# A change to a kernel

A Trainium2 kernel in raw Bass. Each change is traced through the code before it is run; then its result is given, and at the end why.

## The inputs

From the reference program:

~~~python
D_MODEL = 1024
BATCH = 1
SEQ = 512
DEPTH = 1
HG_HEADS = 8
HG_DK = 128
HG_DV = D_MODEL // HG_HEADS
HG_CHUNK = 64
RET_HEADS = 8
RET_DV = D_MODEL // RET_HEADS
RET_DK = RET_DV // 2
RET_CHUNK = 128
ROPE_BASE = 10000.0
EPS = 1e-6
HG_Q = HG_HEADS * HG_DK
HG_V = HG_HEADS * HG_DV
RET_Q = RET_HEADS * RET_DK
RET_V = RET_HEADS * RET_DV
SPLITS = [HG_Q, HG_Q, HG_V, HG_V, RET_Q, RET_Q, RET_V, RET_V, D_MODEL, D_MODEL]
D_IN = sum(SPLITS)
DEPTH_2 = 2
N_A_LAYERS = DEPTH_2 // 2
N_B_LAYERS = DEPTH_2 - N_A_LAYERS
CONV_WIDTH = 31
HEAD_DIM = 64
N_HEADS = D_MODEL // HEAD_DIM
N_KV_HEADS = N_HEADS // 4
GROUP = N_HEADS // N_KV_HEADS
WINDOW = 128
BLOCK = 128
N_BUCKETS = 32
MAX_DISTANCE = 128
D_FF = -(-8 * D_MODEL // (3 * 256)) * 256
NEG_INF = -1e30
_drawn_inputs = setup_inputs
def setup_inputs(seed=0):
    out = dict(first_inputs(seed))
    for name, value in second_inputs(seed + 1).items():
        if name != "x":
            out[name + "_2"] = value
    return out
def setup_inputs(seed=0):
    import zlib
    import numpy as np
    out = dict(_drawn_inputs(seed))
    spreads = {}
    factors = {'norm_g': 3.268,
     'b_ada': 3.12,
     'hg_lb_logits': 7.003,
     'hg_norm_g': 8.0,
     'ret_norm_g': 8.0,
     'conv_b_pw1_2': 3.627,
     'conv_ln_b_2': 3.868,
     'norm_kv_2': 4.274,
     'sinks_2': 8.0}
    for name, (base, spread) in spreads.items():
        noise = np.random.default_rng([zlib.crc32(name.encode()), seed]).standard_normal(out[name].shape)
        drawn = base * np.exp(spread * noise) if base else spread * noise
        out[name] = __import__('jax').numpy.asarray(drawn.astype(out[name].dtype))
    for name, factor in factors.items():
        out[name] = (out[name] * factor).astype(out[name].dtype)
    return out
~~~

## The kernel

This version passes the check below. Parts that the changes do not touch are left out, as marked.

~~~python
from contextlib import ExitStack
import numpy as np
import concourse.bass as bass
from concourse import mybir
F32 = mybir.dt.float32
F32R = mybir.dt.float32r
I32 = mybir.dt.int32
ACT = mybir.ActivationFunctionType
ALU = mybir.AluOpType
AX_X = mybir.AxisListType.X
P = 128
T = 512
D = 1024
KC = D // P
NT = T // P
SLOTS = 4
# ... lines 17 to 19 left out
LEVELS = 7
# ... lines 21 to 23 left out
TAPS = 31
PAD = TAPS - 1
FF_CHUNKS = 22
FF_PARTS = (8, 8, 6)
AH = 16
KVH = 4
HD = 64
BAND = 256
# ... lines 32 to 44 stand in the diff
def tap_schedule():
    stop = {c: SHARED_AT if c == SHARED_CHUNK else TAPS for c in DVE_CHUNKS}
    done, bank, last, order, runs, n = {c: 0 for c in DVE_CHUNKS}, {}, {}, [], [], 0
    free = list(TAP_BANKS)
    for upto in range(1, KC + 1):
        left = sum(stop[c] - done[c] for c in DVE_CHUNKS)
        run = []
        for _ in range(TAP_RUNS[upto - 1] if upto < KC else left):
            new = [c for c in DVE_CHUNKS if c < upto and c not in bank and c not in order]
# ... lines 54 to 60 left out
            n += 1
            if done[c] == stop[c]:
                free.append(bank.pop(c))
                order.append(c)
# ... lines 65 to 72 stand in the diff
def phase_starts():
    sizes = [("pairs", PAIRS * PAIR_CHUNKS), ("w_out", KC), ("pw1", 2 * KC), ("pw2", KC)]
    for layer in range(2):
        if layer == 1:
# ... lines 77 to 79 left out
    at, starts = 0, {}
# ... lines 81 to 85 left out
START, QUADS = phase_starts()
VEC = {}
_at = 0
for _name, _n in (("norm_g", KC), ("b_ada", 3 * KC), ("lb0", KC), ("lb1", KC), ("hg_norm_g", KC),
                  ("ret_norm_g", KC), ("norm_mix", 2 * KC), ("norm_ffn", 2 * KC), ("b_pw1", 2 * KC),
                  ("w_dw", TAPS * KC), ("b_dw", KC), ("ln_g", KC), ("ln_b", KC), ("b_pw2", KC),
                  ("norm_kv", KC), ("norm_final", KC), ("final_g", KC), ("c", KC)):
    VEC[_name] = _at
# ... lines 94 to 101 left out
class Steps:
    def __init__(self, eng, sem):
        self.eng, self.sem = eng, sem
# ... lines 105 to 113 left out
        return self.local
    def wait(self, local=None):
        v = self.base + (self.local if local is None else local)
        self.eng.wait_ge(self.sem, v if self.i is None else self.i * self.per + v)
# ... lines 118 to 124 stand in the diff
        def sb(name, shape, dt=F32, where=ctx):
            return where.enter_context(nc.sbuf_tensor(name, shape, dt))
        def sem(name):
            return ctx.enter_context(nc.semaphore(name))
# ... lines 129 to 142 stand in the diff
        ident = sb("ident", [P, P])
        eps_col = sb("eps_col", [P, 1])
        mod = sb("mod", [P, 3 * KC])
        conv_gain = sb("conv_gain", [P, KC])
# ... lines 147 to 150 left out
        hbuf = sb("hbuf", [P, 4, T])
        sink = sb("sink", [P, AH])
        sink_neg = sb("sink_neg", [P, AH])
# ... lines 154 to 158 left out
        first = ExitStack()
# ... lines 160 to 171 left out
        c_wide = sb("c_wide", [P, 2, D], where=ada_mem)
        ada_mem.close()
        mixed = sb("mixed", [P, KC, T], where=first)
        packed = sb("packed", [P, 2, LEVELS, T // 2], where=first)
# ... lines 176 to 184 left out
        unit = sb("unit", [P, 2, T], where=first)
        at_near = sb("at_near", [P, T], where=first)
        at_far = sb("at_far", [P, 6 * P], where=first)
        at_r = sb("at_r", [P, 2, 10 * P], where=first)
# ... lines 189 to 213 stand in the diff
        kT = sb("kT", [P, 2, T], where=attn_mem)
        vtok = sb("vtok", [P, NT, KVH * HD], where=attn_mem)
        qT = sb("qT", [P, 2, T], where=attn_mem)
        scores = sb("scores", [P, 2, NT, BAND], where=attn_mem)
        pT = sb("pT", [P, 2, 2 * NT - 1, P], where=attn_mem)
        attn_mem.close()
        end_mem = ExitStack()
        y = sb("y", [P, KC, T], where=end_mem)
        end_mem.close()
        second.close()
        gps = ctx.enter_context(nc.psum_tensor("gps", [P, SLOTS, T], F32))
        aps = ctx.enter_context(nc.psum_tensor("aps", [P, 4, T], F32))
        shift_at = [aps[:, 1, 0:P], aps[:, 2, 0:P], aps[:, 3, 0:P], gps[:, 3, 0:P]]
        raw_in = [sem(f"raw_in{j}") for j in range(SLOTS)]
        hi_ready = [sem(f"hi_ready{j}") for j in range(SLOTS)]
        lo_ready = [sem(f"lo_ready{j}") for j in range(SLOTS)]
        tile_done = [sem(f"tile_done{j}") for j in range(SLOTS)]
        evicted = [sem(f"evicted{j}") for j in range(SLOTS)]
# ... lines 232 to 236 left out
        tap_added = sem("tap_added")
# ... lines 238 to 277 left out
        m_lo = sem("m_lo")
        rel_full = sem("rel_full")
        rel_copied = sem("rel_copied")
        rel_out = sem("rel_out")
# ... lines 282 to 292 stand in the diff
        conv_sum = sem("conv_sum")
        mean_done = sem("mean_done")
        center_done = sem("center_done")
        s_full = sem("s_full")
# ... lines 297 to 310 left out
        def vcol(name, c=0):
            return vec[:, VEC[name] + c:VEC[name] + c + 1]
# ... lines 313 to 325 left out
        def close(ap, level):
            return ap.rearrange("p (n e h) -> p n e h", e=2, h=(P >> level) // 2)
# ... lines 328 to 346 left out
        def _(sp):
            def load(I, j):
                sp.dma_start(w_raw[:, j, :], weights[bass.ds(I * SLOTS + j, 1)].rearrange("a p c -> p (a c)"))\
                  .then_inc(raw_in[j], 16)
            for c in range(2):
                k = slice(c * KC // 2, (c + 1) * KC // 2)
                sp.dma_start(x0[:, k, :], x_turned.rearrange("(k p) t -> p k t", p=P)[:, k, :]).then_inc(x_in[c], 16)
            for c in range(KC):
                sp.dma_start(ada_w[:, 2 * c:2 * c + 2, :], ada_in[2 * c:2 * c + 2].rearrange("c p k -> p c k"))\
                  .then_inc(ada_loaded[c], 16)
                if c in (2, 4, 6):
                    load(0, c // 2 - 1)
            load(0, 3)
            sp.dma_start(ident[:], ident_in).then_inc(consts_in, 16)
            sp.dma_start(lvl_mask[:], lvl_in.rearrange("p (l c) -> p l c", l=LEVELS)).then_inc(consts_in, 16)
# ... lines 362 to 368 stand in the diff
            for c in range(KC):
                sp.wait_ge(y_ready, c + 1)
                sp.dma_start(outT[c * P:(c + 1) * P, :], y[:, c, :]).then_inc(out_done, 16)
            sp.wait_ge(out_done, 16 * KC)
        @block.gpsimd
        def _(pool):
            TT = nc.gpsimd.tensor_tensor
            for j in range(SLOTS):
                pool.sem_inc(lo_ready[j], 1)
            def w_low(I, j):
                pool.wait_ge(hi_ready[j], I + 1)
                TT(w_lo[:, j, :], w_raw[:, j, :], w_hi[:, j, :].bitcast(F32), ALU.subtract).then_inc(lo_ready[j], 1)
            for c in range(3):
                w_low(0, c)
            with pool.Fori(0, PAIRS) as p:
# ... lines 384 to 386 left out
            for c in range(FIRST_LOW):
                pool.wait_ge(m_hi, c + 1)
                TT(xa_lo[:, c, :], mixed[:, c, :], xa_hi[:, c, :].bitcast(F32), ALU.subtract).then_inc(m_lo, 1)
            w_low(START["w_out"], 3)
            with pool.Fori(START["w_out"] + 1, START["pw1"]) as i:
                for j in range(SLOTS):
# ... lines 393 to 402 stand in the diff
                if i > 1:
                    pool.wait_ge(tap_added, i - 1)
                if c == SHARED_CHUNK and k == SHARED_AT:
                    pool.wait_ge(conv_done, TAPS_END.index(c) + 1)
                TT(conv[:, c, :], conv[:, c, :], products[(i - 1) % len(products)], ALU.add).then_inc(tap_added, 1)
            def taps(first, last):
                for i in range(max(first, 1), last):
                    tap(i)
            pool.wait_ge(both_ready, 1)
            for n in range(3, 2 * KC):
# ... lines 413 to 426 stand in the diff
            TT(total, conv[:, DVE_CHUNKS[0], :], conv[:, POOL_CHUNK, :], ALU.add).then_inc(conv_sum, 1)
            taps(TAPS, len(POOL_TAPS))
            w_low(START["pw2"], 2)
            w_low(START["pw2"], 3)
            with pool.Fori(START["pw2"] + 1, QUADS) as i:
# ... lines 432 to 434 left out
        def _(act):
            own = Steps(act, act_own)
            def w_high(I, j):
                act.wait_ge(raw_in[j], I * 16 + 16)
                act.wait_ge(tile_done[j], I + 1)
                nc.scalar.copy(w_hi[:, j, :], w_raw[:, j, :]).then_inc(hi_ready[j], 1)
            def ahead(I, j):
                if not isinstance(I, int) or I * SLOTS + j + 3 < QUADS * SLOTS:
# ... lines 443 to 448 left out
            def rms_square(n, c, src):
                if c >= 2:
                    act.wait_ge(sum_done, SUMS[n] - KC + c - 1)
                nc.scalar.activation(sq[:, c % 2, :], src, ACT.Square).then_inc(sq_ready, 1)
# ... lines 453 to 456 left out
            def gain_high(dst, c, gain):
                nc.scalar.mul(dst[:, c, :], res[:, c, :], gain(c)).then_inc(xh_ready, 1)
            act.dma_start(vec[:], vec_in).then_inc(vec_loaded, 16)
            act.dma_start(c_wide[:, 0, :], c_in.to_broadcast([P, D])).then_inc(c_loaded, 16)
            nc.scalar.preload_act_table(ACT.Sigmoid)
            act.wait_ge(vec_loaded, 16)
            nc.scalar.activation(c_col[:, 1, :], vec[:, VEC["c"]:VEC["c"] + KC], ACT.Sigmoid).then_inc(c_sig, 1)
# ... lines 464 to 475 left out
            for c in range(KC):
# ... lines 477 to 482 left out
                nc.scalar.activation(xa_hi[:, c, :], hbuf[:, c % 4, :], ACT.Identity, bias=mod[:, c:c + 1]).then_inc(xh_ready, 1)
            with act.Fori(0, PAIRS) as p:
# ... lines 485 to 492 left out
                def decays(e):
# ... lines 494 to 496 left out
                    nc.scalar.activation(hbuf[:, 1, :], cum[:, e, :], ACT.Exp).then_inc(decay_ready, 1)
                def far_scores(e):
                    u = U_LV[e] + 5
                    nc.scalar.copy(at_far[:, 0:3 * P], bank(u)[:, 0:3 * P]).then_inc(taken[u % 4], 1)
                    nc.scalar.copy(at_far[:, 3 * P:], bank(u + 1)[:, 0:3 * P]).then_inc(taken[(u + 1) % 4], 1)
                def head_square(e, r):
                    nc.scalar.activation(hbuf[:, 2 + r, :], bank(U_AV[e][r]), ACT.Square).then_inc(osq_ready, 1)
# ... lines 504 to 515 left out
                for e in range(2):
                    nc.scalar.activation(forget[:, e, :], chunk(e), ACT.Sigmoid).then_inc(evicted[e], 1)
# ... lines 518 to 524 left out
                act.dma_start(gates[:], ret_tab[bass.ds(p, 1)].rearrange("a p n t -> p (a n) t")).then_inc(tabs_in, 16)
                ahead(at(4), 0)
                decays(0)
                def values(c, r):
                    full(at(c + 1), (c + 1) % SLOTS)
                    act.sem_inc(tile_done[c % SLOTS], 1)
                    for n in range(2):
                        b = gps[:, (c + n) % SLOTS, :]
                        nc.scalar.copy(val[:, 2 * n:2 * n + 2, r, :], b.rearrange("p (t v) -> p t v", t=2))\
                          .then_inc(evicted[(c + n) % SLOTS], 1)
                values(4, 0)
                for n in range(2):
                    b = full(at(6 + n), 2 + n)
                    ahead(at(7 + n), (7 + n) % SLOTS)
                    nc.scalar.copy(rqk[:, n, :], b).then_inc(evicted[2 + n], 1)
                    act.wait_ge(evicted[2 + n], at(6 + n) + 2)
# ... lines 541 to 550 left out
                def gate_product(c, e, first):
# ... lines 552 to 557 left out
                    else:
                        act.wait_ge(evicted[(c - 2) % SLOTS], at(c - 2) + 2)
                        nc.scalar.activation(sq[:, e, :], b, ACT.Sigmoid).then_inc(evicted[c % SLOTS], 1)
# ... lines 561 to 579 left out
            act.dma_start(res[:], xT.rearrange("(k p) t -> p k t", p=P)).then_inc(res_in, 16)
            for c in range(KC):
                if c in (0, KC - 1):
                    act.wait_ge(mixed_ready, 2 * PAIRS + (0 if c == 0 else 1))
# ... lines 584 to 591 stand in the diff
                    if c >= first_ahead:
                        ahead(START[phase] + c // SLOTS, c % SLOTS)
                    act.wait_ge(evicted[c % SLOTS], START[phase] + c // SLOTS + 2)
                    if gain is not None:
# ... lines 596 to 599 left out
                    if double is not None:
                        square = nc.scalar.activation(hbuf[:, c % 2, :], res[:, c, :], ACT.Square, scale=double(c))
                    square.then_inc(sq_ready, 1)
            residual("w_out", RMS_FIRST, lambda c: conv_gain[:, c:c + 1], xb_hi, lambda c: vcol("final_g", c))
            act.wait_ge(sum_done, SUMS[RMS_FIRST])
            own.done(nc.scalar.activation(lnv[:], aps[:, 0, :], ACT.Ln, bias=eps_col[:], scale=1.0 / D))
            nc.scalar.activation(rstd[:], lnv[:], ACT.Exp, scale=-0.5)
            nc.scalar.activation(sq[:, 0, :], lnv[:], ACT.Exp, scale=-1.0).then_inc(rstd_ready, 1)
            act.wait_ge(double_ready, 1)
            act.wait_ge(rstd_ready, RMS_FIRST + 1)
            own.done(nc.scalar.activation(lnv[:], sq[:, 1, :], ACT.Ln, bias=eps_col[:], scale=1.0 / D))
# ... lines 611 to 626 stand in the diff
                    src, w = glu[:, c, k:k + T], vcol("w_dw", c + k * KC)
                    if k == 0 or k == SHARED_AT and c == SHARED_CHUNK:
                        act.wait_ge(evicted[2 * (c % 2)], START["pw1"] + c // 2 + 2)
                    if k == 0:
                        nc.scalar.activation(conv[:, c, :], src, ACT.Identity, bias=vcol("b_dw", c), scale=w).then_inc(product, 1)
                    else:
# ... lines 633 to 661 stand in the diff
            def conv_out(m):
# ... lines 663 to 678 stand in the diff
                rms_square(RMS_LN, c, conv[:, c, :])
            rms_finish(RMS_LN, lnv)
            for c in range(KC):
                act.wait_ge(h_ready, KC + c + 1)
                nc.scalar.activation(conv[:, c, :], hbuf[:, c % 4, :], ACT.Silu, bias=vcol("ln_b", c))
                nc.scalar.activation(xa_hi[:, c, :], hbuf[:, c % 4, :], ACT.Silu, bias=vcol("ln_b", c))\
                  .then_inc(xh_ready, 1)
            ffn_gain = lambda layer: lambda c: vcol("norm_ffn", layer * KC + c)
            residual("pw2", RMS_FF0, ffn_gain(0), xb_hi, first_ahead=1)
            rms_finish(RMS_FF0)
            def ffn(layer, hidden, n_next, gain=None, dst=None):
                for part, n in enumerate(FF_PARTS):
                    f0 = layer * FF_CHUNKS + sum(FF_PARTS[:part])
                    with act.Fori(0, n // 2) as i:
                        I = i + START[f"up{layer}{part}"]
                        for m in range(2):
                            ahead(I, 2 * m)
                            act.wait_ge(evicted[2 * m], I + 2)
# ... lines 697 to 699 left out
                            nc.scalar.copy(hidden[:, bass.ds(i * 2 + m, 1), :], hbuf[:, 2 * m:2 * m + 1, :]).then_inc(ff_hi, 1)
# ... lines 701 to 706 left out
            I = START["kv"]
# ... lines 708 to 719 left out
            for t in range(NT):
                ins = nc.scalar.mul(vtok[:, t, :], gps[:, 2 + t // 2, (t % 2) * 2 * P:(t % 2 + 1) * 2 * P], r_col[:, 1, t:t + 1])
                if t % 2:
                    ins.then_inc(evicted[2 + t // 2], 1)
# ... lines 724 to 730 left out
            def attention_high(c):
                act.wait_ge(o_full, c + 1)
                nc.scalar.copy(xb_hi[:, c, :], gps[:, c % SLOTS, :]).then_inc(o_hi, 1)
# ... lines 734 to 757 left out
        def _(dve):
            own = Steps(dve, dve_own)
            TT, TS, STT = nc.vector.tensor_tensor, nc.vector.tensor_scalar, nc.vector.scalar_tensor_tensor
# ... lines 761 to 764 left out
            for j in range(SLOTS):
                dve.sem_inc(evicted[j], 1)
# ... lines 767 to 770 left out
            def x_build(src, gain, hi, lo):
                dve.wait_ge(rstd_ready, RMS_LN + 1)
                def h(c):
                    STT(hbuf[:, c % 4, :], src[:, c, :], gain(c), lnv[:], ALU.mult, ALU.mult).then_inc(h_ready, 1)
                for c in range(3):
                    h(c)
                for c in range(KC):
                    dve.wait_ge(xh_ready, KC * X_PW2 + c + 1)
                    TT(lo[:, c, :], src[:, c, :], hi[:, c, :].bitcast(F32), ALU.subtract).then_inc(x_ready, 1)
                    if c + 3 < KC:
                        h(c + 3)
            def gain_low(b, c, gain, hi, lo):
                dve.wait_ge(xh_ready, KC * b + c + 1)
                STT(lo[:, c, :], res[:, c, :], gain(c), hi[:, c, :].bitcast(F32), ALU.mult, ALU.subtract).then_inc(x_ready, 1)
# ... lines 785 to 793 left out
            TT(lbt[:, 1, :], l1, lbt[:, 2, :], ALU.subtract).then_inc(lb_shift, 1)
# ... lines 795 to 797 left out
            TT(c_col[:, 0, :], vec[:, VEC["c"]:VEC["c"] + KC], c_col[:, 1, :], ALU.mult).then_inc(c_col_ready, 1)
# ... lines 799 to 808 left out
            def scaled_input(c):
# ... lines 810 to 814 left out
                STT(hbuf[:, c % 4, :], x0[:, c, :], mix_gain[:, c:c + 1], rstd[:], ALU.mult, ALU.mult).then_inc(h_ready, 1)
# ... lines 816 to 834 left out
            with dve.Fori(0, PAIRS) as p:
# ... lines 836 to 840 left out
                def was_evicted(c):
                    dve.wait_ge(evicted[c % SLOTS], at(c) + 2)
# ... lines 843 to 847 left out
                def exponents(e):
# ... lines 849 to 852 left out
                    TT(hbuf[:, 0, :].rearrange("p (e a s) -> p e a s", e=2, a=2), view(x, P - 1, [[P + 1, 2], [P, 2], [0, P]]),
                       x.rearrange("p (e a s) -> p e a s", e=2, a=2), ALU.subtract).then_inc(exps_ready, 1)
# ... lines 855 to 910 left out
                def z_gate(c, e, r, gain):
                    dve.wait_ge(gate_sig, p * 4 + (2 * r + e + 1))
                    STT(gates[:, 2 * r + e, :], gps[:, c % SLOTS, :], vdyn(gain, p * 2 + e), sq[:, e, :],
                        ALU.mult, ALU.mult).then_inc(evicted[c % SLOTS], 1)
# ... lines 915 to 925 left out
                for e in range(2):
                    dve.wait_ge(q_sig, p * 2 + (e + 1))
                    TT(q[:, e, :], gps[:, 2 + e, :], sq[:, e, :], ALU.mult).then_inc(evicted[2 + e], 1)
# ... lines 929 to 937 left out
                for e in range(2):
# ... lines 939 to 944 left out
                    dve.sem_inc(lo_ready[c % SLOTS], 1)
# ... lines 946 to 951 left out
                for e in range(2):
                    was_evicted(4 + e)
                    dve.sem_inc(evicted[e], 1)
                dve.wait_ge(tabs_in, p * 16 + 16)
                for n in range(2):
# ... lines 957 to 959 left out
                    TT(rqk[:, n, :], rqk[:, n, :], unit[:, n, :], ALU.add).then_inc(rot_ready, 1)
# ... lines 961 to 976 left out
                def mix(e):
# ... lines 978 to 981 left out
                    TT(out[:, :, :, 1, :], view(a, 3 * P - 1, back), view(b, 3 * P - 1, back), ALU.add).then_inc(mixed_ready, 1)
# ... lines 983 to 1004 left out
            for c in range(FIRST_LOW, KC):
                dve.wait_ge(m_hi, c + 1)
                dve.wait_ge(mixed_ready, 2 * PAIRS + 1)
# ... lines 1008 to 1016 stand in the diff
            def residual(phase, n, scale=None, shift=None, build=None, double=False):
                def add_squares(m):
                    dve.wait_ge(sq_ready, KC * n + m + 1)
                    if m > 1:
                        dve.wait_ge(sq_used, USED[n] + m - 1)
                    ins = TT(lnv[:], sq[:, 0, :] if m == 1 else lnv[:], sq[:, m % 2, :], ALU.add)
                    if double:
                        total = hbuf[:, 2, :]
                        ins = TT(total, hbuf[:, 0, :] if m == 1 else total, hbuf[:, m % 2, :], ALU.add)
                    ins.then_inc(sq_used, 1)
                for c in range(KC):
                    I, j = START[phase] + c // SLOTS, c % SLOTS
                    b = full(I, j)
                    if scale is not None:
                        ins = STT(res[:, c, :], b, scale(c), res[:, c, :], ALU.mult, ALU.add)
                    elif shift is not None:
                        ins = STT(res[:, c, :], b, shift(c), res[:, c, :], ALU.add, ALU.add)
                    else:
                        ins = TT(res[:, c, :], b, res[:, c, :], ALU.add)
                    ins.then_inc(evicted[j], 1)
# ... lines 1037 to 1040 left out
                if build is not None:
                    dve.wait_ge(evicted[SLOTS - 1], START[phase] + KC // SLOTS + 1)
# ... lines 1043 to 1046 left out
            TS(rel_rows[:], aps[0:AH, 3, 0:REACH + 1], -1.0, None, ALU.mult).then_inc(rel_copied, 1)
# ... lines 1048 to 1052 left out
            def normed_residual(c):
                STT(res[:, c, :], res[:, c, :], vcol("final_g", c), rstd[:], ALU.mult, ALU.mult).then_inc(res_ready, 1)
            made_at = {}
            def taps(plan):
                for c, k, b, last in plan:
                    src, w, bank = glu[:, c, k:k + T], vcol("w_dw", c + k * KC), aps[:, b, :]
                    if k == 0:
                        dve.wait_ge(evicted[2 * (c % 2)], START["pw1"] + c // 2 + 2)
                        before = [n for n, d in enumerate(TAPS_END) if bank_of[d] == b and n < TAPS_END.index(c)]
                        if before:
                            dve.wait_ge(conv_done, before[-1] + 1)
                        made_at[c] = own.mark(TS(bank, src, w, vcol("b_dw", c), ALU.mult, ALU.add))
                    else:
                        own.wait(made_at[c])
                        if not last:
                            made_at[c] = own.mark(STT(bank, src, w, bank, ALU.mult, ALU.add))
                        else:
                            STT(conv[:, c, :], src, w, bank, ALU.mult, ALU.add).then_inc(conv_done, 1)
            bank_of = {c: b for run in TAP_PLAN for c, _, b, _ in run}
            def halves_in(c):
                I, j = START["pw1"] + c // 2, 2 * (c % 2)
                TT(conv[:, c, :], full(I, j + 1), lnv[:], ALU.mult).then_inc(evicted[j + 1], 1)
                own.mark(TT(gps[:, j, :], full(I, j), lnv[:], ALU.mult))
                return I, j
# ... lines 1077 to 1083 stand in the diff
                    taps(TAP_PLAN[c - 1][:-2])
                I, j = halves_in(c)
                scaled_at = own.local
                if c > 0:
                    taps(TAP_PLAN[c - 1][-2:])
                gate(c, I, j, scaled_at)
            taps(TAP_PLAN[KC - 1])
            dve.wait_ge(mean_done, 1)
            for c in range(KC):
                STT(conv[:, c, :], aps[:, 1, :], -1.0 / D, conv[:, c, :], ALU.mult, ALU.add).then_inc(center_done, 1)
# ... lines 1094 to 1097 left out
            x_build(conv, lambda c: vcol("ln_g", c), xa_hi, xa_lo)
# ... lines 1099 to 1102 left out
            def ffn(layer, hidden_hi, hidden_lo, norm, n_next, build=None):
                dve.wait_ge(rstd_ready, norm + 1)
                for part, n in enumerate(FF_PARTS):
                    f0 = layer * FF_CHUNKS + sum(FF_PARTS[:part])
                    with dve.Fori(0, n // 2) as i:
                        I = i + START[f"up{layer}{part}"]
                        for m in range(2):
                            h = hbuf[:, 2 * m, :]
                            dve.wait_ge(ff_lo, i * 2 + (f0 + m + 1))
                            TT(sq[:, m, :], full(I, 2 * m), rstd[:], ALU.mult).then_inc(evicted[2 * m], 1)
                            TT(h, full(I, 2 * m + 1), rstd[:], ALU.mult).then_inc(evicted[2 * m + 1], 1)
                            dve.wait_ge(silu_ready, i * 2 + (f0 + m + 1))
                            dve.wait_ge(evicted[2 * m + 1], I + 2)
                            TT(h, h, sq[:, m, :], ALU.mult).then_inc(ff_ready, 1)
                            dve.wait_ge(ff_hi, i * 2 + (f0 + m + 1))
                            TT(hidden_lo[:, bass.ds(i * 2 + m, 1), :], hbuf[:, 2 * m:2 * m + 1, :],
                               hidden_hi[:, bass.ds(i * 2 + m, 1), :].bitcast(F32), ALU.subtract).then_inc(ff_lo, 1)
                    if part < len(FF_PARTS) - 1:
                        with dve.Fori(0, KC // SLOTS) as i:
                            for j in range(SLOTS):
                                r = res[:, bass.ds(i * SLOTS + j, 1), :]
                                full(i + START[f"down{layer}{part}"], j)
                                TT(r, gps[:, j:j + 1, :], r, ALU.add).then_inc(evicted[j], 1)
# ... lines 1126 to 1130 left out
            for j in range(2):
                TT(kT[:, j, :], full(START["kv"], j), rstd[:], ALU.mult).then_inc(evicted[j], 1)
            TS(sink_neg[:], sink[:], -1.0, None, ALU.mult)
            dve.wait_ge(bias_in, 16)
            def queries(c):
                STT(qT[:, c % 2, :], full(START["q"] + c // SLOTS, c % SLOTS), -HD ** -0.5, rstd[:], ALU.mult, ALU.mult)\
                    .then_inc(evicted[c % SLOTS], 1)
# ... lines 1138 to 1157 left out
            def attention_low(c):
                dve.wait_ge(o_hi, c + 1)
                TT(xb_lo[:, c, :], gps[:, c % SLOTS, :], xb_hi[:, c, :].bitcast(F32), ALU.subtract).then_inc(o_lo, 1)
# ... lines 1161 to 1174 left out
            for c in range(KC):
                STT(y[:, c, :], res[:, c, :], vcol("norm_final", c), rstd[:], ALU.mult, ALU.mult).then_inc(y_ready, 1)
        @block.tensor
        def _(pe):
            mm = nc.tensor.matmul
            for j in range(SLOTS):
                pe.sem_inc(tile_done[j], 1)
            def ready(I, j):
                pe.wait_ge(lo_ready[j], I + 2)
                pe.wait_ge(evicted[j], I + 1)
# ... lines 1185 to 1236 left out
            def sum_squares(n, c):
                pe.wait_ge(sq_ready, KC * n + c + 1)
                mm(aps[:, 0, :], ones[:], sq[:, c % 2, :], start=c == 0, stop=c == KC - 1).then_inc(sum_done, 1)
# ... lines 1240 to 1284 left out
            def pair(p):
# ... lines 1286 to 1338 left out
                def attend(e, r):
# ... lines 1340 to 1347 left out
                    for n in range(2):
                        c = (4, 10)[r] + n
                        pe.wait_ge(evicted[c % SLOTS], at(c) + 2)
                    def values(j):
                        return val[:, TURNED[j], r, e * P:(e + 1) * P]
                    if r == 0:
# ... lines 1354 to 1356 left out
                        for j, (n0, n1) in enumerate(((0, 3), (3, 5), (5, 6))):
                            src = at_far[:, n0 * P:n1 * P]
                            if j == 1:
                                src = src.rearrange("p (x s) -> p x s", x=2)
                            last = mm(later(b, j + 1), values(j), src, start=False, stop=j == 2)
                    else:
                        for j in range(NT):
                            o, n = CAUSAL[j]
                            src = at_r[:, e, o:o + n]
                            if j == 2:
                                src = src.rearrange("p (x s) -> p x s", x=2)
                            last = mm(later(b, j), values(j), src, start=j == 0, stop=j == NT - 1)
                    last.then_inc(bank_full[u % 4], 1)
                def head_sum(e, r):
                    u = U_NORM[e][r]
                    pe.wait_ge(osq_ready, p * 4 + (2 * e + r + 1))
                    mm(bank(u), ones[:], hbuf[:, 2 + r, :], start=True, stop=True).then_inc(bank_full[u % 4], 1)
# ... lines 1374 to 1383 left out
                for c in GATE_CHUNKS:
                    pe.wait_ge(evicted[c % SLOTS], at(c - 4) + 2)
# ... lines 1386 to 1417 left out
            def layer_then(phase, quads, x, operand, between):
                I = START[phase]
# ... lines 1420 to 1423 left out
                with pe.Fori(1, quads) as i:
# ... lines 1425 to 1427 left out
            layer("w_out", xa, first=1)
            pe.wait_ge(hot_in_sem, 32)
            pe.wait_ge(rel_copied, 1)
            mm(aps[0:AH, 3, 0:REACH + 1], rel[:], hot[:], start=True, stop=True).then_inc(rel_full, 1)
# ... lines 1432 to 1463 stand in the diff
            layer("pw2", xa, first=SLOTS)
            def ffn(layer_n, b, norm, x, hidden):
                for part, n in enumerate(FF_PARTS):
                    f0 = layer_n * FF_CHUNKS + sum(FF_PARTS[:part])
# ... lines 1468 to 1470 left out
                    else:
                        with pe.Fori(0, n // 2) as i:
# ... lines 1473 to 1476 left out
                    if part < len(FF_PARTS) - 1:
                        with pe.Fori(0, KC // SLOTS) as i:
# ... lines 1479 to 1483 left out
            I = START["kv"]
# ... lines 1485 to 1489 left out
            def band_scores(c):
                pe.wait_ge(evicted[c % SLOTS], START["q"] + c // SLOTS + 2)
# ... lines 1492 to 1571 left out
def weight_stream(w_ada, w_in, w_out, pw1, pw2, w_kv, w_q, w_o, up, down):
# ... lines 1573 to 1579 left out
    hq, hf, hi, hz = 0, KC, 2 * KC, 3 * KC
# ... lines 1581 to 1590 left out
    for c in range(KC):
        out += [cols(pw1, c), cols(pw1, KC + c)]
    out += [cols(pw2, c) for c in range(KC)]
    heads = head_order()
    for layer in range(2):
        if layer == 1:
            out += [cols(w_kv, c) for c in range(4)]
            wq = w_q.reshape(D, AH, HD)[:, heads].reshape(D, D)
            wo = w_o.reshape(AH, HD, D)[heads].reshape(D, D)
# ... lines 1600 to 1604 left out
            out += [cols(down[layer][f * P:(f + n) * P], c) for c in range(KC)]
            f += n
    assert len(out) == QUADS * SLOTS
    return np.stack([chunk(w) for w in out])
# ... lines 1609 to 1614 stand in the diff
def shape_constants():
    lin = np.linspace(0.0, 1.0, RET_DK // 2, dtype=np.float32)
    inv = (np.float32(1.0) / np.power(np.float32(10000.0), lin)).astype(np.float32)
    ang = (np.arange(T, dtype=np.float32)[:, None] * inv[None, :]).astype(np.float32)
    cos, sin = (np.tile(f(ang.astype(np.float64)).T, (2, 1)) for f in (np.cos, np.sin))
    sin[:ROT_HALF] *= -1.0
    tab = np.zeros((PAIRS, P, 4, T))
    t = np.arange(T)
    for h in range(HEADS):
        rows = slice((h % 2) * RET_DK, (h % 2 + 1) * RET_DK)
# ... lines 1625 to 1628 left out
    lvl = np.zeros((P, LEVELS, T // 2), np.int32)
    for level in range(LEVELS):
        size, h = P >> level, (P >> level) // 2
        mask = np.zeros((P, 2 * P // size, 2, h), np.int32)
# ... lines 1633 to 1641 left out
    hot = np.zeros((33, REACH + 1), np.float32)
# ... lines 1643 to 1653 left out
def kernel(**inputs):
    import concourse.bacc as bacc
    from concourse.bass_utils import run_bass_kernel_spmd
    a = {k: np.asarray(v) for k, v in inputs.items()}
    columns = {
        "norm_g": a["norm_g"], "b_ada": a["b_ada"], "lb0": a["hg_lb_logits"][0], "lb1": a["hg_lb_logits"][1],
        "hg_norm_g": a["hg_norm_g"], "ret_norm_g": a["ret_norm_g"], "norm_mix": a["norm_mix_2"],
        "norm_ffn": a["norm_ffn_2"], "b_pw1": a["conv_b_pw1_2"], "w_dw": a["conv_w_dw_2"], "b_dw": a["conv_b_dw_2"],
# ... lines 1662 to 1665 left out
    arrays = {
        "weights": weight_stream(a["w_ada"][0], a["w_in"][0], a["w_out"][0], a["conv_w_pw1_2"][0], a["conv_w_pw2_2"][0],
                                 a["w_kv_2"], a["w_q_2"][0], a["w_o_2"][0], a["ffn_w_up_2"], a["ffn_w_down_2"]),
        "ada_in": ada_chunks(a["w_ada"][0]),
        "c_in": np.ascontiguousarray(a["c"].reshape(1, D)),
        "xT": np.ascontiguousarray(a["x"][0].T),
# ... lines 1672 to 1677 stand in the diff
    nc = bacc.Bacc("TRN2", target_bir_lowering=False, num_devices=1)
    aps = {k: nc.dram_tensor(f"{k}_dram", v.shape, mybir.dt.from_np(v.dtype), kind="ExternalInput").ap()
           for k, v in arrays.items()}
    scratch = nc.dram_tensor("rel_scratch_dram", (AH, P, REACH + 1), F32, kind="Internal").ap()
    outT = nc.dram_tensor("outT_dram", (D, T), F32, kind="ExternalOutput").ap()
    program(nc, rel_scratch=scratch, outT=outT, **aps)
    r = run_bass_kernel_spmd(nc, [{f"{k}_dram": v for k, v in arrays.items()}], core_ids=[0])
    return np.ascontiguousarray(np.asarray(r.results[0]["outT_dram"]).T)[None]
~~~

## The check

Each version is built for the chip and then run in the instruction-level simulator with its race detector on. The run must end, and the outputs must be finite and agree with the reference within bounds. A version can fail by a data race, a semaphore race, a deadlock, NaN or inf, wrong values, a read of memory that it has not written, or a refusal by the build. The simulator fills memory that was never written with NaN and refuses most reads of bytes that still belong to an earlier tile.

## Change 1, to the kernel above

~~~diff
--- before.py
+++ after.py
@@ -32,13 +32,13 @@
 REACH = 383
 NEG = -1e30
 ADA_CHUNKS = 2 * KC
-DVE_CHUNKS = (0, 2, 3, 4, 5)
+DVE_CHUNKS = (0, 2, 3, 4)
 POOL_CHUNK = 1
 SHARED_CHUNK = 2
-SHARED_AT = 20
-PE_FIRST = 6
+SHARED_AT = 25
+PE_FIRST = 5
 PE_CONV = KC - PE_FIRST
-POOL_TAPS_FROM = 10
+POOL_TAPS_FROM = 6
 POOL_TAPS = [(POOL_CHUNK, k) for k in range(TAPS)] + [(SHARED_CHUNK, k) for k in range(SHARED_AT, TAPS)]
 TAP_BANKS = (0, 2, 3)
 TAP_RUNS = (8, 10, 12, 12, 12, 12, 12)
@@ -65,8 +65,11 @@
         runs.append(run)
     return runs, order
 TAP_PLAN, TAPS_END = tap_schedule()
-TAP_GROUP = 8
-TAP_GROUPS = -(-TAPS // TAP_GROUP)
+FOLD = 4
+TAP_SETS = -(-TAPS // FOLD)
+GROUP = P // FOLD
+SPREAD = (TAP_SETS - 1) * FOLD + T
+GLU = PAD + T + 2
 XB_PAD = 224
 PAIR_CHUNKS = 20
 GATE_CHUNKS = (8, 9)
@@ -118,7 +121,7 @@
     def done(self, ins):
         self.mark(ins)
         self.wait()
-def program(nc, weights, ada_in, c_in, xT, x_turned, vec_in, sinks_in, rel_in, ret_tab, lvl_in, eye_in, tri_in, hot_in, ident_in,
+def program(nc, weights, ada_in, c_in, xT, x_turned, vec_in, sinks_in, rel_in, ret_tab, lvl_in, eye_in, tri_in, hot_in, ident_in, taps_in,
             rel_scratch, outT):
     ctx = ExitStack()
     with ctx:
@@ -129,14 +132,13 @@
         w_raw = sb("w_raw", [P, SLOTS, D])
         w_hi = sb("w_hi", [P, SLOTS, D], F32R)
         w_lo = sb("w_lo", [P, SLOTS, D], F32R)
-        xa_mem = ExitStack()
-        diag_hi = sb("diag_hi", [P, TAP_GROUPS * TAP_GROUP, P], F32R, where=xa_mem)
-        low_mem = ExitStack()
-        diag_lo = sb("diag_lo", [P, TAP_GROUPS * TAP_GROUP, P], F32R, where=low_mem)
-        low_mem.close()
-        x0 = sb("x0", [P, KC, T], where=xa_mem)
-        xa_mem.close()
+        spread_mem = ExitStack()
+        spread = sb("spread", [P, PE_CONV, FOLD, SPREAD], where=spread_mem)
+        spread_mem.close()
         xa_hi = sb("xa_hi", [P, KC, T], F32R)
+        x0_mem = ExitStack()
+        x0 = sb("x0", [P, KC, T], where=x0_mem)
+        x0_mem.close()
         xa_lo = sb("xa_lo", [P, KC, T], F32R)
         vec = sb("vec", [P, VECS])
         ones = sb("ones", [P, P])
@@ -189,25 +191,21 @@
         first.close()
         second = ExitStack()
         sb("line_up", [P, XB_PAD], where=second)
-        turn_mem = ExitStack()
-        turn_hi = sb("turn_hi", [P, TAP_GROUPS * TAP_GROUP, P], F32R, where=turn_mem)
-        turn_lo = sb("turn_lo", [P, TAP_GROUPS * TAP_GROUP, P], F32R, where=turn_mem)
-        turn_mem.close()
         xb_hi = sb("xb_hi", [P, KC, T], F32R, where=second)
         xb_lo = sb("xb_lo", [P, KC, T], F32R, where=second)
         res = sb("res", [P, KC, T], where=second)
+        pack_mem = ExitStack()
+        packs = sb("packs", [P, PE_CONV, FOLD * TAP_SETS, GROUP], where=pack_mem)
+        pack_mem.close()
         bias = sb("bias", [P, AH, BAND], where=second)
         conv_mem = ExitStack()
-        glu = sb("glu", [P, KC, PAD + T], where=conv_mem)
+        glu = sb("glu", [P, KC, GLU], where=conv_mem)
+        tap_table = sb("tap_table", [P, PE_CONV * FOLD * TAP_SETS + GROUP], where=conv_mem)
         early_mem = ExitStack()
         hot = sb("hot", [33, REACH + 1], where=early_mem)
         rel = sb("rel", [33, AH], where=early_mem)
         rel_rows = sb("rel_rows", [AH, REACH + 1], where=early_mem)
         early_mem.close()
-        glu_hi = sb("glu_hi", [P, 2, PAD + T], F32R, where=conv_mem)
-        glu_lo = sb("glu_lo", [P, 2, PAD + T], F32R, where=conv_mem)
-        tap_hi = sb("tap_hi", [P, TAP_GROUPS * TAP_GROUP, PE_CONV], F32R, where=conv_mem)
-        tap_lo = sb("tap_lo", [P, TAP_GROUPS * TAP_GROUP, PE_CONV], F32R, where=conv_mem)
         conv = sb("conv", [P, KC, T], where=conv_mem)
         conv_mem.close()
         attn_mem = ExitStack()
@@ -282,11 +280,9 @@
         bias_in = sem("bias_in")
         res_ready = sem("res_ready")
         sig_ready = sem("sig_ready")
-        glu_high = sem("glu_high")
-        glu_low = sem("glu_low")
-        taps_high = sem("taps_high")
-        taps_ready = sem("taps_ready")
-        diag_ready = sem("diag_ready")
+        taps_loaded = sem("taps_loaded")
+        pack_ready = sem("pack_ready")
+        spread_in = [sem(f"spread_in{m}") for m in range(PE_CONV)]
         conv_full = sem("conv_full")
         conv_copied = sem("conv_copied")
         conv_done = sem("conv_done")
@@ -362,7 +358,25 @@
             sp.dma_start(eye_mask[:], eye_in).then_inc(consts_in, 16)
             sp.dma_start(tri[:], tri_in).then_inc(consts_in, 16)
             sp.dma_start(sink[:], sinks_in.to_broadcast([P, AH])).then_inc(consts_in, 16)
-            with sp.Fori(1, QUADS) as i:
+            with sp.Fori(1, START["pw2"]) as i:
+                for j in range(SLOTS):
+                    sp.wait_ge(lo_ready[j], i + 1)
+                    load(i, j)
+            def spread_out(m):
+                c = PE_FIRST + m
+                sp.wait_ge(evicted[2 * (c % 2)], START["pw1"] + c // 2 + 2)
+                for g in range(FOLD):
+                    for s in range(FOLD):
+                        sp.dma_start(spread[s * GROUP:(s + 1) * GROUP, m, g, :], glu[g * GROUP:(g + 1) * GROUP, c, s:s + SPREAD])\
+                          .then_inc(spread_in[m], 16)
+            for j in range(SLOTS):
+                sp.wait_ge(lo_ready[j], START["pw2"] + 1)
+                load(START["pw2"], j)
+                if j == 2:
+                    spread_out(0)
+            for m in range(1, PE_CONV):
+                spread_out(m)
+            with sp.Fori(START["pw2"] + 1, QUADS) as i:
                 for j in range(SLOTS):
                     sp.wait_ge(lo_ready[j], i + 1)
                     load(i, j)
@@ -393,10 +407,6 @@
                     w_low(i, j)
             for j in range(3):
                 w_low(START["pw1"], j)
-            def low(m):
-                pool.wait_ge(glu_high, m + 1)
-                TT(glu_lo[:, m % 2, :], glu[:, PE_FIRST + m, :], glu_hi[:, m % 2, :].bitcast(F32), ALU.subtract)\
-                    .then_inc(glu_low, 1)
             def tap(i):
                 c, k = POOL_TAPS[i]
                 pool.wait_ge(product, i + 1)
@@ -413,14 +423,12 @@
                 w_low(START["pw1"] + n // SLOTS, n % SLOTS)
                 if n >= POOL_TAPS_FROM:
                     taps(2 * (n - POOL_TAPS_FROM), 2 * (n - POOL_TAPS_FROM) + 2)
-            low(0)
             at = 2 * (2 * KC - POOL_TAPS_FROM)
-            taps(at, at + 6)
-            low(1)
+            taps(at, at + 3)
             w_low(START["pw2"], 0)
-            taps(at + 6, at + 12)
+            taps(at + 3, at + 6)
             w_low(START["pw2"], 1)
-            taps(at + 12, TAPS)
+            taps(at + 6, TAPS)
             total = hbuf[:, 3, :]
             pool.wait_ge(tap_added, TAPS - 1)
             pool.wait_ge(conv_done, TAPS_END.index(DVE_CHUNKS[0]) + 1)
@@ -584,8 +592,7 @@
                 nc.scalar.copy(xa_hi[:, c, :], mixed[:, c, :]).then_inc(m_hi, 1)
             act.dma_start(hot[:], hot_in).then_inc(hot_in_sem, 16)
             act.dma_start(rel[0:32, :], rel_in).then_inc(hot_in_sem, 16)
-            taps = vec[:, VEC["w_dw"]:VEC["w_dw"] + TAP_GROUPS * TAP_GROUP * KC].rearrange("p (k c) -> p k c", c=KC)
-            nc.scalar.copy(tap_hi[:], taps[:, :, PE_FIRST:]).then_inc(taps_high, 1)
+            act.dma_start(tap_table[:], taps_in).then_inc(taps_loaded, 16)
             def residual(phase, n, gain=None, dst=None, double=None, first_ahead=0):
                 tables()
                 for c in range(KC):
@@ -611,16 +618,6 @@
             nc.scalar.activation(sq[:, 0, :], lnv[:], ACT.Exp, scale=-0.5).then_inc(second_ready, 1)
             act.wait_ge(rel_copied, 2)
             act.dma_start(rel_scratch, rel_rows[:, None, :].to_broadcast([AH, P, REACH + 1])).then_inc(rel_out, 16)
-            def diagonal(m, k):
-                hi, lo = ((diag_hi, diag_lo), (turn_hi, turn_lo))[m % 2]
-                nc.scalar.mul(hi[:, k, :], ident[:], tap_hi[:, k, m:m + 1].bitcast(F32))
-                last = nc.scalar.mul(lo[:, k, :], ident[:], tap_lo[:, k, m:m + 1].bitcast(F32))
-                if k % TAP_GROUP == TAP_GROUP - 1 or k == TAPS - 1:
-                    last.then_inc(diag_ready, 1)
-            def diagonals(m, groups):
-                for g in groups:
-                    for k in range(g * TAP_GROUP, min((g + 1) * TAP_GROUP, TAPS)):
-                        diagonal(m, k)
             def tap_products(first, last):
                 for i in range(max(first, 0), max(last, 0)):
                     c, k = POOL_TAPS[i]
@@ -633,29 +630,15 @@
                         if i > len(products):
                             act.wait_ge(tap_added, i - len(products))
                         nc.scalar.mul(products[(i - 1) % len(products)], src, w).then_inc(product, 1)
-            def split_high(m):
-                c = PE_FIRST + m
-                act.wait_ge(evicted[2 * (c % 2)], START["pw1"] + c // 2 + 2)
-                nc.scalar.copy(glu_hi[:, m % 2, :], glu[:, c, :]).then_inc(glu_high, 1)
             nc.scalar.preload_act_table(ACT.Sigmoid)
-            act.wait_ge(taps_ready, 1)
             for c in range(KC):
                 I, j = START["pw1"] + c // 2, 2 * (c % 2)
                 ahead(I, j)
-                if c < TAP_GROUPS:
-                    diagonals(0, (c,))
                 ahead(I, j + 1)
-                if c > PE_FIRST:
-                    split_high(c - PE_FIRST - 1)
-                tap_products(4 * c - 14, 4 * c - 12)
+                tap_products(4 * c + 6 - 2 * POOL_TAPS_FROM, 4 * c + 8 - 2 * POOL_TAPS_FROM)
                 act.wait_ge(evicted[j + 1], I + 2)
                 nc.scalar.activation(conv[:, c, :], conv[:, c, :], ACT.Sigmoid, bias=vcol("b_pw1", c + KC)).then_inc(sig_ready, 1)
-                if c == PE_FIRST:
-                    act.wait_ge(rel_out, 16)
-                    band = bass.AP(rel_scratch.tensor, P - 1, [[REACH, P], [P * (REACH + 1), AH], [1, BAND]])
-                    act.dma_start(bias[:], band).then_inc(bias_in, 16)
-                tap_products(4 * c - 12, 4 * c - 10)
-            split_high(PE_CONV - 1)
+                tap_products(4 * c + 8 - 2 * POOL_TAPS_FROM, 4 * c + 10 - 2 * POOL_TAPS_FROM)
             for j in range(SLOTS):
                 act.wait_ge(evicted[j], START["pw2"] + 1)
             ahead(START["pw2"], 0)
@@ -663,16 +646,13 @@
                 act.wait_ge(conv_full, m + 1)
                 nc.scalar.activation(conv[:, PE_FIRST + m, :], gps[:, m, :], ACT.Identity, bias=vcol("b_dw", PE_FIRST + m))\
                   .then_inc(conv_copied, 1)
-            at = 4 * KC - 14
-            for k in range(TAPS):
-                diagonal(1, k)
-                if k % 4 == 3:
-                    tap_products(at, at + 3)
-                    at += 3
-                if k == 3 * TAP_GROUP - 1:
-                    conv_out(0)
+            at = 4 * KC + 6 - 2 * POOL_TAPS_FROM
             tap_products(at, len(POOL_TAPS))
-            conv_out(1)
+            for m in range(PE_CONV):
+                conv_out(m)
+            act.wait_ge(rel_out, 16)
+            band = bass.AP(rel_scratch.tensor, P - 1, [[REACH, P], [P * (REACH + 1), AH], [1, BAND]])
+            act.dma_start(bias[:], band).then_inc(bias_in, 16)
             tables()
             for c in range(KC):
                 act.wait_ge(center_done, c + 1)
@@ -1008,9 +988,13 @@
                 TT(xa_lo[:, c, :], mixed[:, c, :], xa_hi[:, c, :].bitcast(F32), ALU.subtract).then_inc(m_lo, 1)
             nc.vector.memset(rel[32:33, :], NEG).then_inc(rel_copied, 1)
             nc.vector.memset(glu[:, :, 0:PAD], 0.0)
-            taps = vec[:, VEC["w_dw"]:VEC["w_dw"] + TAP_GROUPS * TAP_GROUP * KC].rearrange("p (k c) -> p k c", c=KC)
-            dve.wait_ge(taps_high, 1)
-            TT(tap_lo[:], taps[:, :, PE_FIRST:], tap_hi[:].bitcast(F32), ALU.subtract).then_inc(taps_ready, 1)
+            nc.vector.memset(glu[:, :, PAD + T:], 0.0)
+            dve.wait_ge(taps_loaded, 16)
+            n = FOLD * TAP_SETS
+            mask = tap_table[:, None, PE_CONV * n:].to_broadcast([P, n, GROUP])
+            for m in range(PE_CONV):
+                TT(packs[:, m], tap_table[:, m * n:(m + 1) * n, None].to_broadcast([P, n, GROUP]), mask, ALU.mult)\
+                    .then_inc(pack_ready, 1)
             dve.wait_ge(res_in, 16)
             for j in range(2):
                 dve.wait_ge(evicted[2 + j], START["w_out"] + 1)
@@ -1077,7 +1061,7 @@
             def gate(c, I, j, scaled_at):
                 dve.wait_ge(sig_ready, c + 1)
                 own.wait(scaled_at)
-                STT(glu[:, c, PAD:], gps[:, j, :], vcol("b_pw1", c), conv[:, c, :], ALU.add, ALU.mult).then_inc(evicted[j], 1)
+                STT(glu[:, c, PAD:PAD + T], gps[:, j, :], vcol("b_pw1", c), conv[:, c, :], ALU.add, ALU.mult).then_inc(evicted[j], 1)
             dve.wait_ge(both_ready, 1)
             for c in range(KC):
                 if c > 0:
@@ -1432,32 +1416,32 @@
             layer_then("pw1", KC // 2, xb, x_wait(X_CONV_IN), lambda: sum_running(RMS_FIRST, double=True))
             def add_to_mean(src, first=False, last=False):
                 return mm(aps[:, 1, :], ones[:], src, start=first, stop=last)
+            def packed_taps(m):
+                pe.wait_ge(pack_ready, m + 1)
+                pe.wait_ge(evicted[m], START["pw2"] + 1)
+                pe.wait_ge(spread_in[m], 16 * FOLD * FOLD)
+                for q in range(TAP_SETS):
+                    for g in range(FOLD):
+                        last = mm(gps[g * GROUP:(g + 1) * GROUP, m, :], packs[:, m, g * TAP_SETS + q, :],
+                                  spread[:, m, g, q * FOLD:q * FOLD + T], start=q == 0, stop=q == TAP_SETS - 1)
+                last.then_inc(conv_full, 1)
             for m in range(PE_CONV):
-                pe.wait_ge(glu_low, m + 1)
-                pe.wait_ge(evicted[m], START["pw2"] + 1)
-                hi, lo = ((diag_hi, diag_lo), (turn_hi, turn_lo))[m % 2]
-                for k in range(TAPS):
-                    if k % TAP_GROUP == 0:
-                        pe.wait_ge(diag_ready, m * TAP_GROUPS + k // TAP_GROUP + 1)
-                    out, src = gps[:, m, :], slice(k, k + T)
-                    mm(out, hi[:, k, :], glu_hi[:, m % 2, src], start=k == 0, stop=False)
-                    mm(out, hi[:, k, :], glu_lo[:, m % 2, src], start=False, stop=False)
-                    last = mm(out, lo[:, k, :], glu_hi[:, m % 2, src], start=False, stop=k == TAPS - 1)
-                    if m == PE_CONV - 1 and k == 3 * TAP_GROUP:
-                        pe.wait_ge(conv_sum, 1)
-                        add_to_mean(hbuf[:, 3, :], first=True)
-                        pe.wait_ge(conv_done, TAPS_END.index(DVE_CHUNKS[2]) + 1)
-                        add_to_mean(conv[:, DVE_CHUNKS[2], :])
-                        pe.wait_ge(conv_copied, 1)
-                        add_to_mean(conv[:, PE_FIRST, :])
-                last.then_inc(conv_full, 1)
+                packed_taps(m)
+                if m == 1:
+                    pe.wait_ge(conv_sum, 1)
+                    add_to_mean(hbuf[:, 3, :], first=True)
+                    pe.wait_ge(conv_copied, 1)
+                    add_to_mean(conv[:, PE_FIRST, :])
+            pe.wait_ge(conv_copied, 2)
+            add_to_mean(conv[:, PE_FIRST + 1, :])
+            pe.wait_ge(conv_copied, PE_CONV)
+            add_to_mean(conv[:, KC - 1, :])
+            pe.wait_ge(tap_added, len(POOL_TAPS) - 1)
+            add_to_mean(conv[:, SHARED_CHUNK, :])
             for c in TAPS_END[-2:]:
                 pe.wait_ge(conv_done, TAPS_END.index(c) + 1)
-                add_to_mean(conv[:, c, :])
-            pe.wait_ge(tap_added, len(POOL_TAPS) - 1)
-            add_to_mean(conv[:, SHARED_CHUNK, :])
-            pe.wait_ge(conv_copied, PE_CONV)
-            add_to_mean(conv[:, KC - 1, :], last=True).then_inc(mean_done, 1)
+                last = add_to_mean(conv[:, c, :], last=c == TAPS_END[-1])
+            last.then_inc(mean_done, 1)
             for c in range(KC):
                 sum_squares(RMS_LN, c)
             dense_abreast(START["pw2"], xa, lambda k: pe.wait_ge(xh_ready, KC * X_PW2 + k + 1), x_wait(X_PW2))
@@ -1609,6 +1593,12 @@
 def ada_chunks(w_ada):
     return np.stack([m for c in range(KC) for m in (np.ascontiguousarray(w_ada[:, (KC + c) * P:(KC + c + 1) * P].T),
                                                     chunk(w_ada[:, c * P:(c + 1) * P]))])
+def tap_sets(w_dw):
+    taps = np.zeros((FOLD * TAP_SETS, D), np.float32)
+    taps[:TAPS] = w_dw
+    taps = taps[:, PE_FIRST * P:].reshape(TAP_SETS, FOLD, PE_CONV, FOLD, GROUP)
+    packed = taps.transpose(1, 4, 2, 3, 0).reshape(P, PE_CONV * FOLD * TAP_SETS)
+    return np.concatenate([packed, np.tile(np.eye(GROUP, dtype=np.float32), (FOLD, 1))], 1)
 def token_order():
     tiles = np.arange(T).reshape(NT, P)
     return np.concatenate([tiles[0], tiles[2], tiles[1][::-1], tiles[3][::-1]])
@@ -1672,6 +1662,7 @@
         "x_turned": np.ascontiguousarray(a["x"][0].T[:, token_order()]),
         "vec_in": np.ascontiguousarray(np.concatenate([columns[n].reshape(-1) for n in VEC]).reshape(VECS, P).T),
         "sinks_in": np.ascontiguousarray(a["sinks_2"].reshape(1, AH)[:, heads]),
+        "taps_in": np.ascontiguousarray(tap_sets(a["conv_w_dw_2"].reshape(TAPS, D))),
         "rel_in": np.ascontiguousarray(a["rel_bias_2"][:, heads]),
     }
     arrays |= {f"{k}_in" if k != "ret_tab" else k: v for k, v in shape_constants().items()}
~~~

### Trace

1. Hunks in order.
 - Constants: `DVE_CHUNKS` loses 5, `SHARED_AT` becomes 25, `PE_FIRST` 5, so `PE_CONV` = 3, and `POOL_TAPS_FROM` 6.
 - `FOLD` 4, `TAP_SETS` 8, `GROUP` 32, `SPREAD` 7·4+512 = 540, `GLU` 544.
 - New argument `taps_in`.
 - `spread` laid over `xa_hi`/`xa_lo`; `x0` placed again.
 - `turn_*`, `glu_hi/lo`, `tap_hi/lo` go; `packs` lies over `bias`; `glu` widens; `tap_table` precedes `early_mem`.
 - Semaphores `taps_loaded`, `pack_ready`, `spread_in` replace five.
 - SP: weight loop split, `spread_out` added.
 - Pool: `low` removed, tap counts moved.
 - ACT: diagonals and splits removed; the `rel_out` wait and `bias` load move behind all `conv_out`.
 - DVE: tail memset of `glu`, three products into `packs`; `gate` writes `PAD:PAD + T`.
 - PE: `packed_taps` into 32-partition pieces of `gps[:, m]`, mean order changed.
 - Host: `tap_sets`, `taps_in`.

2. Does the tap algebra hold? `tap_sets` reshapes taps to (q, s, m, g, i) and transposes to (s, i, m, g, q), so row s·32+i, column m·32+g·8+q holds tap 4q+s of channel g·32+i. `packs` multiplies by the tiled identity. `spread` row s·32+i, slot g, column x is `glu[g*32+i, c, s+x]`; the matmul reads x from 4q to 4q+511. The product is tap 4q+s times glu at 4q+s+t. At q=7, s=3 the tap is 31, which is zero, and the glu column reaches 542. The DMA itself reads to s+540-1 = 542. Those columns are covered by `nc.vector.memset(glu[:, :, PAD + T:], 0.0)` over 542..543. The values agree.

3. Are the matmuls legal? The output is `gps[g*GROUP:(g+1)*GROUP, m, :]`: 32 partitions starting at 0/32/64/96, 512 fp32, one bank. The Trainium skill's PSUM page states that the `first_mm` clear covers only the written quadrants of the bank, so four interleaved groups in four quadrants do not erase each other. `start=q == 0` opens each g once. The row group is full height, so the warning about different row tiles does not apply.

4. Spread memory. `spread` takes 3·4·540·4 = 25920 bytes over `xa_hi` (16384) and the start of `xa_lo`. The last read of those before is the w_out layer. SP first waits `evicted[2] >= START["pw1"]+4` (c=5, I=pw1+2), after pw1 matmuls that follow w_out on the PE. The next writes of `xa_hi` are the SiLU copies behind `mean_done`, which follows all conv matmuls. Was `x0` moved? Before, it stood after `diag_hi` (32·128·4 = 16384 bytes), that is, at `xa_lo`; it still does.

5. SP order: can it hang? pw2 loads 0, 1 and 2 wait `lo_ready[j] >= pw2+1`, which pool gives by `w_low` of the last pw1 quad. Then `spread_out(0)` waits for the gate of chunk 5, and load 3 follows. ACT's loop looks ahead by three, so `ahead` for the last pw1 chunk needs pw2 chunk 2 only, issued already. Chunk 3 is needed by `ahead(START["pw2"], 0)` after the loop. Chunk 6 waits `evicted[0]` at pw1+5, chunk 7 `evicted[2]` at pw1+5; both are gates of I=pw1+3. No cycle appears. `spread_in[m]` gets 16 DMAs of 16, and PE waits 16·16 = 256: the full sum.

6. Tap counts. Pool: n=6..15 gives 20 taps, then `at`=20, to 23, 26, 31. ACT: `4*c-6` to `4*c-4`, then to `4*c-2`; at c=7 this ends at 26, and `at`=26 continues. Contiguous. `conv_out(0)` no longer comes before the last products, but pool's `conv_sum` needs only DVE chunk 0 and taps to 31, and PE's m=1 stop waits on ACT's `conv_copied`, which depends on m=0 only. No cycle.

7. `packs` over `bias`. DVE writes it after `taps_loaded`; PE reads behind `pack_ready`; `bias` is loaded by ACT after `conv_out(2)`, which waits `conv_full` 3, behind the last packs read. Closed. Its earlier place in `first` holds pair buffers in lines left out; DVE passes `mixed_ready` 2·PAIRS+1 first.

8. The removed buffers between `early_mem` and `conv`: what did they separate? `early_mem` holds `hot` (384·4 = 1536 bytes), `rel` (64) and `rel_rows` (1536), and is closed. Before, the bytes then went to `glu_hi` (2·542·4 = 4336), `glu_lo`, `tap_hi`, `tap_lo`, and `conv` began about 9200 bytes past the start of `hot`. `rel_rows` lay at 1600..3136, inside `glu_hi`. `glu_hi` was first written by `split_high(0)` in trip c=7, after ACT's trip c=6 had waited `act.wait_ge(rel_out, 16)`. So that wait guarded the reuse.
 Now `conv` begins where `hot` begins. `conv[:, 0, :]` covers 0..2048 and `conv[:, 1, :]` 2048..4096. `rel_rows` at 1600..3136, partitions 0..15, falls in both.

9. Who orders the new overlap? The reader is `act.dma_start(rel_scratch, rel_rows[:, None, :].to_broadcast([AH, P, REACH + 1])).then_inc(rel_out, 16)`, moving 16·128·384·4 = 3145728 bytes. The writer is DVE's first trip, `TT(conv[:, c, :], full(I, j + 1), lnv[:], ALU.mult)` with c=0, then c=1. DVE waits `both_ready` and `full`, which is a PE count. The DMA stands behind the instruction that raises `second_ready`, on ACT, and its completion shows only in `rel_out`. The only printed wait on `rel_out` now stands after `conv_out(2)`, long after `conv[:, 0, :]` is written. ACT's sigmoid on `conv[:, 0, :]` writes the same bytes too, and issue order on ACT's queue is not completion of the DMA: the DMA page says data has landed only at the full increment. Lines 1048 to 1052 and `full` are left out, but the former version had its needed guard in ACT, and no printed line gives DVE that order.

10. Remaining places. `hot` and `rel` are read by the PE matmul that raises `rel_full`, and DVE copies after it, so those bytes are free. Mean: 0+1, 5, 6, 7, 2 and the last two of `TAPS_END`, 3 and 4 if the hidden schedule ends with them; `aps[:, 1]` is not a tap bank.

11. Weighing: algebra, counts and waits on the new path hold. The fault is the reuse of `rel_rows` by `conv` with the `rel_out` guard moved behind it; a 3 MiB read is unordered with the DVE writes. If the write comes early, the bias would also be wrong, but the detector meets the unordered pair first. The forecast is a data race in SBUF between the scratch DMA and the first `conv` writes.

Verdict before the run: it fails with a data race (chance of passing: 7 in 100).

### Result

The version read memory that it had not written, or went out of bounds.

~~~text
RuntimeError: Attempt to read data for sbuf tensor rel_rows (id: 68) accessed memory that's potentially conflicting with
  - conv (line 129, 
~~~

## Trying a fix

Steps 8 and 9 found it: the message's `rel_rows` is the scratch DMA's source, `conv` the tensor laid over its bytes 1600..3136; the rest is cut off. A repair needs order or separate bytes. The deleted gap of about 9200 bytes pays for 3136, so no engine needs a new wait.

~~~diff
--- before.py
+++ after.py
@@ -202,9 +202,7 @@
         glu = sb("glu", [P, KC, GLU], where=conv_mem)
         tap_table = sb("tap_table", [P, PE_CONV * FOLD * TAP_SETS + GROUP], where=conv_mem)
-        early_mem = ExitStack()
-        hot = sb("hot", [33, REACH + 1], where=early_mem)
-        rel = sb("rel", [33, AH], where=early_mem)
-        rel_rows = sb("rel_rows", [AH, REACH + 1], where=early_mem)
-        early_mem.close()
+        hot = sb("hot", [33, REACH + 1], where=conv_mem)
+        rel = sb("rel", [33, AH], where=conv_mem)
+        rel_rows = sb("rel_rows", [AH, REACH + 1], where=conv_mem)
         conv = sb("conv", [P, KC, T], where=conv_mem)
         conv_mem.close()
~~~

`conv` now starts behind `rel_rows`, so its first writes cannot reach the DMA's source. From the start of `glu`, `conv` ends at 17408 + 512 + 3136 + 16384 = 37440 bytes, against about 42,900 before the change, so the space fits. Attention memory overlaps `rel_rows` only after `bias_in`, behind `rel_out`. The remaining risk is a second fault in `spread`, `packs` or the left-out schedule, which the first run may have hidden. Chance of passing: 82 in 100.

The patched version passed the check.

The run confirms that separate bytes for `rel_rows` and `conv` remove the refusal; the patched version was not run on a chip. The patch cures the fault and gives up 3136 bytes of reuse, none of the change. A DVE wait for `rel_out` before the first `conv` write would order the pair too, but it was not run. "1600..3136" counts from the start of `hot`; "only after `bias_in`" guesses at left-out writers of `scores` and `pT`, which both lie over `rel_rows`.

## Why change 1 failed

Closing an allocation stack frees addresses for the layout; it does not wait for a read in flight at run time. Before the change, ACT's wait came ahead of the first write to the buffer that reused those bytes.

On a chip the hazard is real: the Trainium skill's DMA page says only the full semaphore count shows completion, so the broadcast could pick up conv values and put them into the attention bias.

The trace in hindsight. Steps 8 and 9 found the cause; step 11 chose the wrong class. It assumed that "the detector meets the unordered pair first", without weighing the check's own rule that the simulator "refuses most reads of bytes that still belong to an earlier tile". Two tensors shared the bytes, so the ownership refusal was a candidate for being first. The forecast should have been a refused read of `rel_rows`, which the result counts as a read of memory not written or out of bounds.

Step 9 called the pair unordered, which the printed code supports. Step 8's account of the earlier guard is right as well.

Step 6's "depends on m=0 only" is too narrow: on ACT's queue `conv_out(0)` also stands behind `tap_products(at, len(POOL_TAPS))`, which waits on `tap_added`. The conclusion of no cycle still holds, since the patched version has the same lines and passed.

To carry over. When the tensors on a stack of reused allocations change, recompute which later tensor now lies over each closed one, and find what orders the last accesses to the closed one, a DMA's completion included, before the first write of the later one. If two different tensors share the bytes, weigh the ownership check as well as a race report.
